# A change to a kernel

A Trainium2 kernel in raw Bass. Each change is traced through the code before it is run; then its result is given, and at the end why.

## The inputs

From the reference program:

~~~python
D_MODEL = 1024
BATCH = 1
SEQ = 1024
DEPTH = 2
RMS_EPS = 1e-5
CONV_WIDTH = 4
MLSTM_HEADS = 4
MLSTM_DH = D_MODEL // (2 * MLSTM_HEADS)
MLSTM_W = MLSTM_HEADS * MLSTM_DH
MLSTM_CHUNK = 64
DIFF_HEADS = 4
DIFF_DH = D_MODEL // (4 * DIFF_HEADS)
DIFF_DV = 2 * DIFF_DH
DIFF_QK_W = DIFF_HEADS * DIFF_DH
DIFF_W = DIFF_HEADS * DIFF_DV
Q_BLOCK = 128
AB_SPLITS = (2 * MLSTM_W, MLSTM_W, MLSTM_W, MLSTM_HEADS, MLSTM_HEADS,
             2 * DIFF_QK_W, 2 * DIFF_QK_W, DIFF_W)
AB_IN = sum(AB_SPLITS)
AB_OUT_IN = MLSTM_W + DIFF_W
SSM_INNER = 2 * D_MODEL
SSM_HEADDIM = 64
SSM_HEADS = SSM_INNER // SSM_HEADDIM
SSM_STATE = 128
SSM_GROUPS = 8
SSM_HPG = SSM_HEADS // SSM_GROUPS
SSM_CONV_CH = SSM_INNER + 2 * SSM_GROUPS * SSM_STATE
SSM_IN = SSM_INNER + SSM_CONV_CH + SSM_HEADS
SSM_CHUNK = 64
D_FF = 4 * D_MODEL
kernel_name = "hybrid_mlstm_diffattn_mamba2"
~~~

The reference program's inputs, by name, type and shape:

~~~text
x: float32 [1, 1024, 1024]
norm_mix_g: float32 [2, 1024]
norm_mlp_g: float32 [2, 1024]
ab_w_in: float32 [1, 1024, 3592]
ab_conv_w: float32 [1, 4, 1024]
ab_conv_b: float32 [1, 1024]
ab_i_bias: float32 [1, 4]
ab_f_bias: float32 [1, 4]
ab_mnorm_g: float32 [1, 512]
ab_lam_q1: float32 [1, 64]
ab_lam_k1: float32 [1, 64]
ab_lam_q2: float32 [1, 64]
ab_lam_k2: float32 [1, 64]
ab_dnorm_g: float32 [1, 512]
ab_w_out: float32 [1, 1024, 1024]
ssm_w_in: float32 [1, 1024, 6176]
ssm_conv_w: float32 [1, 4, 4096]
ssm_conv_b: float32 [1, 4096]
ssm_dt_bias: float32 [1, 32]
ssm_a_log: float32 [1, 32]
ssm_d: float32 [1, 32]
ssm_norm_g: float32 [1, 2048]
ssm_w_out: float32 [1, 2048, 1024]
mlp_w1: float32 [2, 1024, 4096]
mlp_w2: float32 [2, 4096, 1024]
final_g: float32 [1024]
~~~

## The kernel

This version passes the check below. Parts that the changes do not touch are left out, as marked.

~~~python
from contextlib import ExitStack, contextmanager
import numpy as np
import concourse.bass as bass
from concourse import mybir
F32 = mybir.dt.float32
F32R = mybir.dt.float32r
ALU = mybir.AluOpType
ACT = mybir.ActivationFunctionType
AX = mybir.AxisListType
P = 128
HALF = 512
D = 1024
T = 1024
KD = D // P
NC = T // P
# ... lines 16 to 37 left out
class Tally:
# ... lines 39 to 41 left out
    def next(self, sem, by=1):
        key = sem.name
        self.rel[key] = self.rel.get(key, 0) + by
        value = self.base.get(key, 0) + self.rel[key]
        if self.i is not None:
            value = self.i * self.per[key] + value
        return value
    def skip(self, sem, by=1):
        self.rel[sem.name] = self.rel.get(sem.name, 0) + by
    def loop(self, n, body):
        engine, base = self.e, self.base
        for key, v in self.rel.items():
            base[key] = base.get(key, 0) + v
        self.rel, self.e = {}, Silent()
        body(0)
        self.per, self.rel, self.e = self.rel, {}, engine
        with engine.Fori(0, n) as i:
            self.i = i
            body(i)
        for key, v in self.per.items():
            base[key] = base.get(key, 0) + n * v
        self.rel, self.per, self.i = {}, None, None
def trunk(nc, x, norm_mix_g, norm_mlp_g, ab_w_in, ab_conv_w, ab_conv_b, ab_i_bias, ab_f_bias,
# ... lines 65 to 67 left out
    with ExitStack() as ctx:
# ... lines 69 to 72 left out
        X = sb("X", [P, KD, T])
        HH = sb("HH", [P, KD, T], F32R)
        HL = sb("HL", [P, KD, T], F32R)
# ... lines 76 to 81 left out
        gains = sb("gains", [P, 4, KD])
# ... lines 83 to 100 left out
        y_hi, y_lo = z_hi[:, 0:2, :], z_hi[:, 2:4, :]
        gate_hi, gate_lo = (z_hi[:, m, 0:KD * 36].rearrange("p (k n) -> p k n", k=KD) for m in range(2))
# ... lines 103 to 120 left out
        pair = [ctx.enter_context(nc.psum_tensor(f"pair{k}", [P, 2, HALF], F32)) for k in range(4)]
        w_loaded = [sem(f"w_loaded{s}") for s in range(2)]
        w_split = [sem(f"w_split{s}") for s in range(2)]
        unit_done = [sem(f"unit_done{s}") for s in range(2)]
        part_done = [sem(f"part_done{s}") for s in range(4)]
        pair_free = [sem(f"pair_free{s}") for s in range(4)]
        dve_done, act_done, pool_done = (sem(f"{n}_done") for n in ("dve", "act", "pool"))
# ... lines 128 to 130 left out
        turned_done = [sem(f"turned_done{s}") for s in range(2)]
        x_read = [sem(f"x_read{s}") for s in range(2)]
# ... lines 133 to 212 left out
        v_turned = sem("v_turned")
        values_ready = sem("values_ready")
        vd_ready = sem("vd_ready")
        vd_turned = sem("vd_turned")
# ... lines 217 to 225 left out
        y_ready = sem("y_ready")
# ... lines 227 to 236 left out
        def load_unit(t, slot, dst, src):
            t.e.wait_ge(w_split[slot], t.next(w_split[slot]))
            t.e.sem_inc(begun, 1)
            t.e.dma_start(dst, src).then_inc(w_loaded[slot], 16)
        def split_unit(t, slot):
            t.e.wait_ge(w_loaded[slot], t.next(w_loaded[slot], 16))
            t.e.wait_ge(unit_done[slot], t.next(unit_done[slot]))
# ... lines 244 to 246 left out
            t.e.tensor_tensor(w_lo[:, slot, :], w_raw[:, slot, :], w_hi[:, slot, :].bitcast(F32),
                              ALU.subtract).then_inc(w_split[slot], 1)
        def products(t, ps, m, slot, col, rhs_hi, rhs_lo, first, last):
            for w, r in ((w_hi, rhs_hi), (w_hi, rhs_lo), (w_lo, rhs_hi)):
                for n in range(2):
                    ins = t.e.matmul(ps[0:m, n, :], w[:, slot, col:col + m], r[:, n * HALF:(n + 1) * HALF],
                                     start=first and w is w_hi and r is rhs_hi,
                                     stop=last and w is w_lo)
            return ins
        def project(t, slot, ks=range(KD), fresh=False):
            if 0 in ks:
                t.e.wait_ge(w_split[slot], t.next(w_split[slot]))
                t.e.wait_ge(pair_free[slot], t.next(pair_free[slot]))
            for k in ks:
                if fresh:
                    t.e.wait_ge(low_ready, t.next(low_ready))
                ins = products(t, pair[slot], P, slot, k * P, HH[:, k, :], HL[:, k, :], k == 0, k == KD - 1)
            if KD - 1 in ks:
                ins.then_inc(unit_done[slot], 1)
# ... lines 266 to 268 left out
        def sp_x(t):
            def body(i):
                for b in range(2):
                    t.e.wait_ge(x_read[b], t.next(x_read[b]))
                    t.e.dma_start(x_in[:, b, :], x[0, bass.ds(i * 2 * P + b * P, P), :]).then_inc(x_loaded[b], 16)
            t.loop(NC // 2, body)
        def pe_x(t):
            t.e.wait_ge(const_ready, t.next(const_ready))
            def body(i):
                for b in range(2):
                    t.e.wait_ge(x_loaded[b], t.next(x_loaded[b], 16))
                    t.e.wait_ge(pair_free[b], t.next(pair_free[b]))
                    for k in range(KD):
                        ins = t.e.transpose(pair[b][:, k // 4, k % 4 * P:(k % 4 + 1) * P],
                                            x_in[:, b, k * P:(k + 1) * P], ident[:, :])
                    ins.then_inc(turned_done[b], 1)
# ... lines 285 to 298 stand in the diff
            for k in range(KD):
                t.e.wait_ge(x_tile_ready, t.next(x_tile_ready))
                t.e.activation(HH[:, k, :], X[:, k, :], ACT.Copy,
                               scale=gains[:, which, k:k + 1]).then_inc(high_ready, 1)
                t.e.wait_ge(sq_used, t.next(sq_used))
                t.e.activation(squares[:, k % 2, :], X[:, k, :], ACT.Square).then_inc(sq_ready, 1)
            t.e.wait_ge(norm_sum, t.next(norm_sum))
            t.e.activation(R[:, :], flat(pair[3]), ACT.Ln, scale=1.0 / D, bias=eps_col[:, 0:1]).then_inc(act_done, 1)
            t.e.wait_ge(act_done, t.next(act_done))
            t.e.sem_inc(pair_free[3], 1)
            t.e.activation(R[:, :], R[:, :], ACT.Exp, scale=power).then_inc(r_ready, 1)
        def norm_tile(t, which, k):
            t.e.wait_ge(high_ready, t.next(high_ready))
            t.e.scalar_tensor_tensor(out=HL[:, k, :], in0=X[:, k, :], scalar=gains[:, which, k:k + 1],
# ... lines 313 to 322 left out
            if k == KD - 1:
                t.e.sem_inc(sum_ready, 1)
        def add_tile(t, k, p, norm):
            if norm is None:
                t.e.tensor_tensor(X[:, k, :], X[:, k, :], flat(pair[p]), ALU.add).then_inc(pair_free[p], 1)
            else:
                t.e.tensor_tensor(X[:, k, :], X[:, k, :], flat(pair[p]), ALU.add).then_inc(dve_done, 1)
                t.e.wait_ge(dve_done, t.next(dve_done))
                t.e.sem_inc(pair_free[p], 1)
                t.e.sem_inc(x_tile_ready, 1)
                if k > 0:
                    norm_tile(t, norm, k - 1)
                if k == KD - 1:
                    norm_tile(t, norm, k)
        def pe_first_unit(t):
            project(t, 0, fresh=True)
            t.e.wait_ge(sum_ready, t.next(sum_ready))
            t.e.wait_ge(pair_free[3], t.next(pair_free[3]))
            for n in range(2):
                ins = t.e.matmul(pair[3][:, n, :], ones[:, :], square_sum[:, n * HALF:(n + 1) * HALF],
# ... lines 343 to 345 left out
        def sp_mlp(t, l):
            w1 = mlp_w1[l].rearrange("(k p) n -> p k n", p=P)
            w2 = mlp_w2[l].rearrange("(k p) n -> p k n", p=P)
            def body(i):
                for j in range(4):
                    load_unit(t, j % 2, w_raw[:, j % 2, :].rearrange("p (k n) -> p k n", k=KD),
                              w1[:, :, bass.ds(i * FB + j * P, P)])
                for j in range(4):
                    load_unit(t, j % 2, w_raw[:, j % 2, :].rearrange("p (k n) -> p k n", k=4),
                              w2[:, bass.ds(i * 4, 4), j * 2 * P:(j + 1) * 2 * P])
            t.loop(N_FB, body)
        def pool_units(t, n, slots):
            def body(i):
                for s in slots:
                    split_unit(t, s)
            t.loop(n, body)
# ... lines 362 to 365 left out
        def pe_mlp(t):
            def body(i, first):
                for j in range(1 if first else 0, 4):
                    project(t, j % 2)
                for j in range(4):
                    t.e.wait_ge(w_split[j % 2], t.next(w_split[j % 2]))
                    for m, k in Z_IN_TURN if j else Z_LATE:
                        p = mlp_pair(j, m)
                        if k == 0:
                            t.e.wait_ge(pair_free[p], t.next(pair_free[p]))
                        if j == 0 and m == 0:
                            t.e.wait_ge(z_low, t.next(z_low))
                        ins = products(t, pair[p], P, j % 2, k * 2 * P + m * P, z_hi[:, k, :],
                                       z_lo[:, k, :], k == 0, k == 3)
                        if k == 3:
                            ins.then_inc(unit_done[j % 2] if m else part_done[p], 1)
            body(0, True)
            t.loop(N_FB - 1, lambda i: body(i, False))
        def dve_mlp(t, norm):
            t.e.wait_ge(r_ready, t.next(r_ready))
            def body(i, norm):
                for j in range(4):
                    t.e.wait_ge(unit_done[j % 2], t.next(unit_done[j % 2]))
                    t.e.scalar_tensor_tensor(out=z[:, j % 2, :], in0=flat(pair[j % 2]), scalar=0.0, in1=R[:, :],
                                             op0=ALU.max, op1=ALU.mult).then_inc(dve_done, 1)
                    t.e.wait_ge(dve_done, t.next(dve_done))
                    t.e.sem_inc(z_ready, 1)
                    t.e.sem_inc(pair_free[j % 2], 1)
                    t.e.wait_ge(z_high, t.next(z_high))
                    t.e.tensor_tensor(z_lo[:, j, :], z[:, j % 2, :], z_hi[:, j, :].bitcast(F32),
                                      ALU.subtract).then_inc(z_low, 1)
                for j in range(4):
                    for m in range(2):
                        p = mlp_pair(j, m)
                        if m:
                            t.e.wait_ge(unit_done[j % 2], t.next(unit_done[j % 2]))
                        else:
                            t.e.wait_ge(part_done[p], t.next(part_done[p]))
                        add_tile(t, 2 * j + m, p, norm)
            t.loop(N_FB - 1, lambda i: body(i, None))
            body(N_FB - 1, norm)
        def act_mlp(t):
            def body(i):
                for j in range(4):
                    t.e.wait_ge(z_ready, t.next(z_ready))
                    t.e.activation(z[:, j % 2, :], z[:, j % 2, :], ACT.Square).then_inc(act_done, 1)
                    t.e.wait_ge(act_done, t.next(act_done))
                    t.e.activation(z_hi[:, j, :], z[:, j % 2, :], ACT.Copy).then_inc(z_high, 1)
            t.loop(N_FB, body)
# ... lines 415 to 420 left out
        qd, kd, vd = cut(1), cut(2), cut(3).rearrange("p (c e) -> p c e", c=NC)
# ... lines 422 to 425 left out
        o_t = cut(6)
        conv_y, conv_th = cut(7), cut(8)
        mq, mk = cut(9), cut(10)
        v_tok = cut(4).rearrange("p (c e) -> p c e", c=NC)
        kw_tok = cut(12).rearrange("p (c e) -> p c e", c=NC)
        c_all = conv_th.rearrange("p (c e) -> p c e", c=NC)
        h_tok = conv_y.rearrange("p (c e) -> p c e", c=NC)
        o_gate = mk
        hm_t = mq
        gate_raw = cut(13)[:, 0:KD * 36].rearrange("p (k n) -> p k n", k=KD)
        lam_rows = cut(12)[:, 0:4 * AD].rearrange("p (a n) -> p a n", a=4)
        def pair_chunks(p):
            return pair[p][:, :, :].rearrange("p a (c n) -> p (a c) n", n=P)
# ... lines 439 to 465 left out
        def pe_gates(t):
# ... lines 467 to 469 left out
            for k in range(KD):
                for w, r in ((gate_hi, HH), (gate_hi, HL), (gate_lo, HH)):
                    for n in range(2):
                        ins = t.e.matmul(pair[2][0:M, n, :], w[:, k, :], r[:, k, n * HALF:(n + 1) * HALF],
                                         start=(k == 0 and w is gate_hi and r is HH),
                                         stop=(k == KD - 1 and w is gate_lo))
# ... lines 476 to 567 left out
        def act_gates(t):
# ... lines 569 to 572 left out
            t.e.activation(rows_e[f, :], rows_f[f, :], ACT.Abs).then_inc(act_done, 1)
            t.e.wait_ge(act_done, t.next(act_done))
# ... lines 575 to 581 left out
            t.e.activation(row_w[h, :], row_w[h, :], ACT.Exp).then_inc(act_done, 1)
            t.e.wait_ge(act_done, t.next(act_done))
# ... lines 584 to 600 left out
        def halves(qb):
            return (width(qb) + HALF - 1) // HALF
        def pe_scores(t, qb, m):
            t.e.wait_ge(pair_free[2], t.next(pair_free[2]))
            part = slice(m * AD, (m + 1) * AD)
            for n in range(halves(qb)):
                w = min(HALF, width(qb) - n * HALF)
                ins = t.e.matmul(pair[2][:, n, 0:w], qd[part, qb * P:(qb + 1) * P],
                                 kd[part, n * HALF:n * HALF + w], start=True, stop=True)
# ... lines 610 to 620 left out
        def pe_values(t, qb):
            t.e.wait_ge(probs_t_ready, t.next(probs_t_ready))
            for kb in range(qb + 1):
                ins = t.e.matmul(pair[3][:, 1, 0:P], vd[:, kb, :], prob_t[:, kb * P:(kb + 1) * P],
# ... lines 625 to 654 left out
        def act_turned(t, qb, n):
            w = min(HALF, width(qb) - n * HALF)
            t.e.wait_ge(probs_turned, t.next(probs_turned))
            t.e.activation(prob_t[:, n * HALF:n * HALF + w], pair[3][:, 0, 0:w], ACT.Copy).then_inc(probs_t_ready, 1)
        def act_values(t, qb):
            t.e.wait_ge(values_ready, t.next(values_ready))
            t.e.activation(o_t[:, qb * P:(qb + 1) * P], pair[3][:, 1, 0:P], ACT.Copy).then_inc(act_done, 1)
            t.e.wait_ge(act_done, t.next(act_done))
            t.e.sem_inc(pair_free[3], 1)
        def turn(t, p, src):
            t.e.wait_ge(pair_free[p], t.next(pair_free[p]))
            for c in range(NC):
                ins = t.e.transpose(turned(p, c), src(c), ident[:, :])
            return ins
        def scaled(t, out, s, by=1.0):
            t.e.wait_ge(unit_done[s], t.next(unit_done[s]))
# ... lines 671 to 694 left out
        def dve_conv(t, out, y, th, s, w, m, beside=nothing, late=nothing):
            dve_conv_begin(t, s)
            beside()
# ... lines 698 to 709 left out
        def sp_projections(t, i, units):
            w = ab_w_in[0].rearrange("(k p) n -> p k n", p=P)
            for j, c in enumerate(units):
                load_unit(t, j % 2, w_raw[:, j % 2, :].rearrange("p (k n) -> p k n", k=KD),
                          w[:, :, bass.ds(i * P + c, P)])
        def pe_attend(t, beside):
            for qb in range(NC + 1):
                if qb < NC:
                    pe_scores(t, qb, 0)
                if qb >= 1:
                    pe_turn_probs(t, qb - 1, 0)
# ... lines 721 to 726 stand in the diff
                if qb < NC and beside:
# ... lines 728 to 733 stand in the diff
                ins = t.e.matmul(pair[2][:, n, :], ones[:, :], prob[0][0][:, n * HALF:(n + 1) * HALF],
                                 start=True, stop=True)
            ins.then_inc(o_sum, 1)
        def dve_unit(t, j, i):
            if j < 2:
                dve_conv(t, (mq, mk)[j], conv_y, conv_th, j % 2, conv_w, bass.ds(i + j * MH, 1))
                t.e.sem_inc(mqk_ready, 1)
            elif j == 2:
                scaled(t, conv_y, 0)
                t.e.sem_inc(mv_ready, 1)
# ... lines 744 to 746 left out
        def act_unit(t, j, i):
            if j < 2:
                act_conv(t, conv_y, conv_th, conv_w, conv_b, bass.ds(i + j * MH, 1))
        def dve_attend(t, i, beside):
            for qb in range(NC):
                unit = qb // 2 - 1
                col = bass.ds(i + 1 + unit * MH, 1)
                dve_scores(t, qb, 0)
                if beside and qb in (2, 4):
                    dve_conv_begin(t, unit)
                if beside and qb in (3, 5):
                    dve_conv_taps(t, conv_y, conv_w, col, (2,))
                if beside and qb == 6:
# ... lines 760 to 765 stand in the diff
                    dve_conv_silu(t, (mq, mk)[unit], conv_y, conv_th)
                    t.e.sem_inc(mqk_ready, 1)
            if beside:
                dve_unit(t, 3, i + 1)
            for _ in range(2 * halves(NC - 1)):
                t.e.wait_ge(probs_turned, t.next(probs_turned))
            t.e.tensor_scalar(bias_dist, bias_dist, SLOPE, None, ALU.mult).then_inc(dve_done, 1)
            t.e.wait_ge(dve_done, t.next(dve_done))
            t.e.sem_inc(gates_free, 1)
            t.e.wait_ge(o_rstd, t.next(o_rstd))
            t.e.tensor_tensor(o_t, o_t, prob[0][1], ALU.mult).then_inc(o_normed, 1)
            t.e.wait_ge(y_high, t.next(y_high))
            t.e.scalar_tensor_tensor(out=y_lo[:, 1, :], in0=o_t, scalar=dnorm[:, bass.ds(i, 1)],
                                     in1=y_hi[:, 1, :].bitcast(F32), op0=ALU.mult,
                                     op1=ALU.subtract).then_inc(y_ready, 1)
        def act_attend(t, i, beside):
            for qb in range(NC + 1):
# ... lines 783 to 786 left out
                if beside and qb in (2, 4):
                    act_conv_tap(t, conv_y, conv_w, conv_b, bass.ds(i + 1 + (qb // 2 - 1) * MH, 1))
                if beside and qb in (3, 5):
                    act_conv_tanh(t, conv_y, conv_th)
# ... lines 791 to 796 left out
            t.e.activation(prob[0][0], o_t, ACT.Square).then_inc(o_squared, 1)
            t.e.wait_ge(o_sum, t.next(o_sum))
            t.e.activation(prob[0][1], flat(pair[2]), ACT.Ln, scale=1.0 / DH, bias=eps_col[:, 0:1]).then_inc(act_done, 1)
            t.e.wait_ge(act_done, t.next(act_done))
# ... lines 801 to 803 left out
            t.e.activation(y_hi[:, 1, :], o_t, ACT.Copy, scale=dnorm[:, bass.ds(i, 1)]).then_inc(y_high, 1)
# ... lines 805 to 808 left out
            t.e.dma_start(inter, ab_rows[1, bass.ds(i, 1), :].to_broadcast([P, T])).then_inc(gates_here, 16)
        def sp_out(t, i):
            wo = ab_w_out[0].rearrange("(a r) n -> r a n", a=2)
            for j in range(2):
                load_unit(t, j, w_raw[:, j, :].rearrange("p (a n) -> p a n", a=2),
                          wo[bass.ds(i * P, P), :, j * HALF:(j + 1) * HALF])
        def pe_out(t, j):
            t.e.wait_ge(w_split[j], t.next(w_split[j]))
            for m in range(4):
                p = 2 + m % 2
                t.e.wait_ge(pair_free[p], t.next(pair_free[p]))
# ... lines 820 to 825 stand in the diff
                if m == 3:
                    t.e.wait_ge(unit_done[j], t.next(unit_done[j]))
                else:
                    t.e.wait_ge(part_done[p], t.next(part_done[p]))
                add_tile(t, 4 * j + m, p, norm)
# ... lines 831 to 838 stand in the diff
            for c in range(NC):
                ins = t.e.matmul(turned(3, c), mk[:, c * P:(c + 1) * P], mq[:, c * P:(c + 1) * P],
                                 start=True, stop=True)
            ins.then_inc(qk_done, 1)
            t.e.wait_ge(kw_ready, t.next(kw_ready))
            t.e.wait_ge(v_tok_ready, t.next(v_tok_ready))
            t.e.wait_ge(pair_free[2], t.next(pair_free[2]))
            for c in range(NC - 1):
                t.e.matmul(turned(2, c), kw_tok[:, c, :], v_tok[:, c, :], start=True, stop=True)
                ins = t.e.matmul(pair[2][:, 1, 3 * P + c:3 * P + c + 1], kw_tok[:, c, :], ones[:, 0:1],
                                 start=True, stop=True)
            ins.then_inc(state_parts, 1)
            project(t, 1)
            if out:
                t.e.wait_ge(y_ready, t.next(y_ready, 2))
                pe_out(t, 0)
# ... lines 855 to 858 left out
            for c in range(NC):
                w = gate_w[:, c * P:(c + 1) * P]
                q = mq[:, c * P:(c + 1) * P]
                t.e.matmul(turned(3, c), w, v_tok[:, c, :], start=True, stop=(c == 0))
                if c > 0:
                    t.e.matmul(turned(3, c), q, c_all[:, c, :], start=False, stop=True)
                ins = t.e.matmul(pair[2][:, 0, c:c + 1], w, ones[:, 0:1], start=True, stop=(c == 0))
                if c > 0:
                    ins = t.e.matmul(pair[2][:, 0, c:c + 1], q, n_all[:, c:c + 1], start=False, stop=True)
            ins.then_inc(num_ready, 1)
            if out:
                pe_out(t, 1)
            project(t, 0)
# ... lines 872 to 878 stand in the diff
            t.e.tensor_tensor(chunks(gate_w), chunks(gate_w), g_col.to_broadcast([P, NC, P]), ALU.add).then_inc(dve_done, 1)
            t.e.wait_ge(dve_done, t.next(dve_done))
            t.e.scalar_tensor_tensor(out=chunks(gate_w), in0=chunks(gate_w), scalar=0.0,
                                     in1=causal[:, :, :].to_broadcast([P, NC, P]), op0=ALU.min,
                                     op1=ALU.add).then_inc(decay_ready, 1)
            t.e.wait_ge(k_turned, t.next(k_turned))
            t.e.tensor_tensor(kw_tok, pair_chunks(3), gate_cols[:, 1, :, bass.ds(i, 1)].to_broadcast([P, NC, P]),
                              ALU.mult).then_inc(dve_done, 1)
            t.e.wait_ge(dve_done, t.next(dve_done))
            t.e.sem_inc(pair_free[3], 1)
# ... lines 889 to 930 left out
            t.e.tensor_tensor(h_tok, pair_chunks(3),
# ... lines 932 to 939 left out
            t.e.tensor_reduce(den[:, 2, :], kw_tok, AX.X, ALU.add).then_inc(h_squared, 1)
# ... lines 941 to 945 left out
            scaled(t, o_t, 0)
# ... lines 947 to 949 left out
            t.e.scalar_tensor_tensor(out=hm_t, in0=o_gate, scalar=1.0, in1=flat(pair[3]), op0=ALU.add,
                                     op1=ALU.mult).then_inc(dve_done, 1)
            t.e.wait_ge(dve_done, t.next(dve_done))
            t.e.sem_inc(pair_free[3], 1)
            t.e.sem_inc(hm_ready, 1)
            t.e.wait_ge(y_high, t.next(y_high))
            t.e.scalar_tensor_tensor(out=y_lo[:, 0, :], in0=hm_t, scalar=mnorm[:, bass.ds(i, 1)],
                                     in1=y_hi[:, 0, :].bitcast(F32), op0=ALU.mult,
                                     op1=ALU.subtract).then_inc(y_ready, 1)
        def act_mlstm(t, i):
# ... lines 960 to 968 stand in the diff
            t.e.wait_ge(k_turned, t.next(k_turned))
            t.e.activation(o_gate, conv_in[:, 3:3 + T], ACT.Tanh, scale=0.5).then_inc(mo_tanh, 1)
            t.e.wait_ge(h_squared, t.next(h_squared))
            t.e.activation(den[:, 3, :], den[:, 2, :], ACT.Ln, scale=1.0 / DH, bias=eps_col[:, 0:1]).then_inc(act_done, 1)
            t.e.wait_ge(act_done, t.next(act_done))
            t.e.activation(den[:, 3, :], den[:, 3, :], ACT.Exp, scale=-0.5).then_inc(h_rstd, 1)
# ... lines 975 to 983 stand in the diff
            t.e.wait_ge(rows_made, t.next(rows_made, 2))
            t.e.dma_start(ab_rows[0], neg_g[0:MH, :]).then_inc(rows_kept, 16)
            t.e.dma_start(ab_rows[1], inter_row[0:MH, :]).then_inc(rows_kept, 16)
            t.e.wait_ge(rows_kept, t.next(rows_kept, 32))
            sp_gate_rows(t, 0)
            w = ab_w_in[0].rearrange("(k p) n -> p k n", p=P)
            for s, c in ((1, C_DK), (0, C_DV)):
                load_unit(t, s, w_raw[:, s, :].rearrange("p (k n) -> p k n", k=KD), w[:, :, c:c + P])
            def body(i):
                sp_projections(t, i + 1, U_MLSTM)
                w = ab_w_in[0].rearrange("(k p) n -> p k n", p=P)
                for j, c in enumerate((C_DQ, C_DK)):
                    load_unit(t, j, w_raw[:, j, :].rearrange("p (k n) -> p k n", k=KD), w[:, :, bass.ds((i + 1) * P + c, P)])
                    if j == 0:
                        sp_gate_rows(t, i + 1)
                sp_out(t, i)
                load_unit(t, 0, w_raw[:, 0, :].rearrange("p (k n) -> p k n", k=KD), w[:, :, bass.ds((i + 1) * P + C_DV, P)])
            t.loop(MH - 1, body)
# ... lines 1002 to 1007 left out
                split_unit(t, s)
        def pe_ab(t):
            for j in range(1, 5):
                project(t, j % 2)
            pe_gate_cols(t)
            pe_mlstm(t, False)
            def body(i):
                t.e.wait_ge(qk_ready, t.next(qk_ready))
                pe_attend(t, True)
                pe_mlstm(t, True)
# ... lines 1018 to 1026 stand in the diff
            def body(i):
                dve_attend(t, i, True)
# ... lines 1029 to 1034 stand in the diff
            act_mlstm(t, 0)
            def body(i):
                act_attend(t, i, True)
                act_mlstm(t, i + 1)
            t.loop(MH - 1, body)
            act_attend(t, MH - 1, False)
        C_Z, C_X, C_B, C_C = 0, INNER, 2 * INNER, 2 * INNER + G * NS
        C_DT = C_C + G * NS
        M_B, M_C = INNER // P, INNER // P + G
        c_t, b_t = cut(0), cut(1)
        x_t = [cut(2), cut(3)]
# ... lines 1046 to 1057 left out
        dt_raw = cut(9)[:, 0:KD * SH].rearrange("p (k n) -> p k n", k=KD)
        def sp_ssm_small(t):
            w = ssm_w_in[0].rearrange("(k p) n -> p k n", p=P)
            col = dict(allow_slow_non_contiguous=True)
            t.skip(resid_ready, max(ssm_at - 1, 0))
# ... lines 1063 to 1074 left out
        def pe_steps(t):
            t.e.wait_ge(gate_split, t.next(gate_split))
            t.e.wait_ge(pair_free[2], t.next(pair_free[2]))
            for k in range(KD):
                for w, r in ((gate_hi, HH), (gate_hi, HL), (gate_lo, HH)):
                    for n in range(2):
                        ins = t.e.matmul(pair[2][0:SH, n, :], w[:, k, 0:SH], r[:, k, n * HALF:(n + 1) * HALF],
                                         start=(k == 0 and w is gate_hi and r is HH),
                                         stop=(k == KD - 1 and w is gate_lo))
            ins.then_inc(gates_done, 1)
        def pe_step_cols(t):
            t.e.wait_ge(rows_turn, t.next(rows_turn))
            t.e.wait_ge(pair_free[3], t.next(pair_free[3]))
            for q, row in enumerate((dt_row, a_row, wa_row)):
                for c in range(NC):
                    at = q * NC * SH + c * SH
                    ins = t.e.transpose(pair[3][:, at // HALF, at % HALF:at % HALF + SH], row[0:SH, c * P:(c + 1) * P],
# ... lines 1092 to 1151 left out
        def act_steps(t):
# ... lines 1153 to 1156 left out
            t.e.activation(u_row[h, :], dt_row[h, :], ACT.Abs).then_inc(act_done, 1)
            t.e.wait_ge(act_done, t.next(act_done))
            t.e.activation(u_row[h, :], u_row[h, :], ACT.Exp, scale=-1.0).then_inc(act_done, 1)
            t.e.wait_ge(act_done, t.next(act_done))
# ... lines 1161 to 1166 left out
            t.e.activation(wa_row[h, :], wa_row[h, :], ACT.Exp).then_inc(act_done, 1)
            t.e.wait_ge(act_done, t.next(act_done))
            t.e.sem_inc(rows_turn, 1)
            t.e.activation(ea_row[h, :], a_row[h, :], ACT.Exp).then_inc(act_done, 1)
            t.e.wait_ge(act_done, t.next(act_done))
            t.e.sem_inc(ea_ready, 1)
            t.e.sem_inc(srows_made, 1)
        def sp_ssm(t):
            w = ssm_w_in[0].rearrange("(k p) n -> p k n", p=P)
            wo = ssm_w_out[0].rearrange("(q a p) n -> q p a n", a=2, p=P)
            def unit(s, at):
                load_unit(t, s, w_raw[:, s, :].rearrange("p (k n) -> p k n", k=KD), w[:, :, at])
            def out_unit(i, j):
                load_unit(t, j, w_raw[:, j, :].rearrange("p (a n) -> p a n", a=2),
                          wo[bass.ds(i, 1), :, :, j * HALF:(j + 1) * HALF].rearrange("q p a n -> (q p) a n"))
# ... lines 1182 to 1225 left out
            t.loop(G - 2, lambda i: group(i + 1, True, True))
# ... lines 1227 to 1236 left out
        def pe_ssm_out(t, j):
            t.e.wait_ge(w_split[j], t.next(w_split[j]))
            for m, p in enumerate(OUT_PAIRS[j]):
                t.e.wait_ge(pair_free[p], t.next(pair_free[p]))
                for k in range(2):
                    ins = products(t, pair[p], P, j, k * HALF + m * P, y_hi[:, k, :], y_lo[:, k, :], k == 0, k == 1)
                ins.then_inc(unit_done[j] if m == 3 else part_done[p], 1)
        def dve_ssm_out(t, j, lo, hi, norm=None):
            for m in range(lo, hi):
                p = OUT_PAIRS[j][m]
                if m == 3:
                    t.e.wait_ge(unit_done[j], t.next(unit_done[j]))
                else:
                    t.e.wait_ge(part_done[p], t.next(part_done[p]))
                add_tile(t, 4 * j + m, p, norm)
        def pe_ssm(t):
# ... lines 1253 to 1268 left out
            def group(out, more):
                project(t, 0)
                project(t, 1)
                if not out:
                    pe_step_cols(t)
                t.e.wait_ge(bc_ready, t.next(bc_ready, 2))
                turn(t, 2, lambda c: b_t[:, c * P:(c + 1) * P]).then_inc(b_turned, 1)
                t.e.wait_ge(pair_free[3], t.next(pair_free[3]))
                for c in range(NC):
                    ins = t.e.matmul(turned(3, c), b_t[:, c * P:(c + 1) * P], c_t[:, c * P:(c + 1) * P],
                                     start=True, stop=True)
                ins.then_inc(cb_done, 1)
                t.e.wait_ge(x_ready, t.next(x_ready))
                turn(t, 2, lambda c: x_t[0][:, c * P:(c + 1) * P]).then_inc(x_turned, 1)
# ... lines 1283 to 1291 stand in the diff
                    t.e.wait_ge(pair_free[2 + m], t.next(pair_free[2 + m]))
                    for c in range(NC - 1):
# ... lines 1294 to 1300 stand in the diff
                y(1)
                if more:
                    project(t, 0)
                t.e.wait_ge(y_squares, t.next(y_squares))
                t.e.wait_ge(pair_free[2], t.next(pair_free[2]))
                for n in range(2):
                    ins = t.e.matmul(pair[2][:, n, :], ones[:, :], z_t[0][:, n * HALF:(n + 1) * HALF],
                                     start=True, stop=True)
                ins.then_inc(y_sum, 1)
                if more:
                    project(t, 1)
            project(t, 1)
            group(False, True)
            t.loop(G - 2, lambda i: group(True, True))
            group(True, False)
            t.e.wait_ge(y_ready, t.next(y_ready, 2))
            pe_ssm_out(t, 0)
            pe_ssm_out(t, 1)
        def dve_ssm(t, norm):
            def conv(out, s, m, beside=nothing, late=nothing):
                dve_conv(t, out, ssm_y, ssm_th, s, sconv_w, m, beside, late)
            def group(i, out, more):
# ... lines 1323 to 1329 left out
                def times_dt(m):
                    t.e.wait_ge(x_turned, t.next(x_turned))
                    t.e.tensor_tensor(x_dt[:, :, m * P:(m + 1) * P].rearrange("p c (r e) -> p c r e", r=2),
                                      pair_chunks(2).rearrange("p c (r e) -> p c r e", r=2),
# ... lines 1334 to 1364 left out
                t.e.scalar_tensor_tensor(out=chunks(cb), in0=causal[:, :, :].to_broadcast([P, NC, P]), scalar=0.0,
                                         in1=pair_chunks(3), op0=ALU.is_ge, op1=ALU.mult).then_inc(dve_done, 1)
# ... lines 1367 to 1426 left out
                def low(m):
                    t.e.wait_ge(y_high, t.next(y_high))
                    t.e.scalar_tensor_tensor(out=y_lo[:, m, :], in0=y_t[m], scalar=snorm[:, bass.ds(i * 2 + m, 1)],
                                             in1=y_hi[:, m, :].bitcast(F32), op0=ALU.mult,
                                             op1=ALU.subtract).then_inc(y_ready, 1)
# ... lines 1432 to 1438 left out
            t.loop(G - 2, lambda i: group(i + 1, True, True))
# ... lines 1440 to 1442 left out
        def act_ssm(t):
            def conv(m):
                act_conv(t, ssm_y, ssm_th, sconv_w, sconv_b, m)
            def decays(i, r):
                m = r % 2
                t.e.wait_ge(mix_here[m], t.next(mix_here[m], 16))
                for c in range(NC):
                    part = slice(c * P, (c + 1) * P)
                    t.e.activation(mix[m][:, part], mix[m][:, part], ACT.Relu, scale=-1.0,
                                   bias=step_cols[:, 1, c, bass.ds(i * HPG + r, 1)]).then_inc(act_done, 1)
                t.e.wait_ge(act_done, t.next(act_done, NC))
                t.e.activation(mix[m], mix[m], ACT.Exp, scale=-1.0).then_inc(decay_exp, 1)
            def group(i, more):
                conv(bass.ds(i * 2, 1))
                t.e.wait_ge(b_turned, t.next(b_turned))
                t.e.activation(b_tok, pair_chunks(2), ACT.Copy).then_inc(act_done, 1)
                t.e.wait_ge(act_done, t.next(act_done))
# ... lines 1460 to 1476 left out
                t.e.activation(z_t[1], flat(pair[2]), ACT.Ln, scale=1.0 / GW, bias=eps_col[:, 0:1]).then_inc(act_done, 1)
                t.e.wait_ge(act_done, t.next(act_done))
                t.e.sem_inc(pair_free[2], 1)
                t.e.activation(z_t[1], z_t[1], ACT.Exp, scale=-0.5).then_inc(y_rstd, 1)
                for m in range(2):
                    t.e.wait_ge(y_normed, t.next(y_normed))
                    t.e.activation(y_hi[:, m, :], y_t[m], ACT.Copy, scale=snorm[:, bass.ds(i * 2 + m, 1)]).then_inc(y_high, 1)
# ... lines 1484 to 1486 left out
            t.loop(G - 2, lambda i: group(i + 1, True))
# ... lines 1488 to 1491 left out
        def pe_final(t):
            t.e.wait_ge(resid_ready, t.next(resid_ready))
            for c in range(NC):
                b = c % 4
                t.e.wait_ge(pair_free[b], t.next(pair_free[b]))
                for k in range(KD):
                    ins = t.e.transpose(pair[b][:, k // 4, k % 4 * P:(k % 4 + 1) * P],
                                        X[:, k, c * P:(c + 1) * P], ident[:, :])
                ins.then_inc(turned_done[c % 2], 1)
        def act_final(t):
            for c in range(NC):
                b = c % 4
                t.e.wait_ge(turned_done[c % 2], t.next(turned_done[c % 2]))
                t.e.activation(sq_out[:, c % 2, :], pair[b][:, :, :].rearrange("p a n -> p (a n)"), ACT.Square,
                               accum_out=ss[:, c:c + 1]).then_inc(act_done, 1)
                t.e.wait_ge(act_done, t.next(act_done))
                t.e.activation(rstd[:, c:c + 1], ss[:, c:c + 1], ACT.Ln, scale=1.0 / D,
                               bias=eps_col[:, 0:1]).then_inc(act_done, 1)
                t.e.wait_ge(act_done, t.next(act_done))
# ... lines 1511 to 1535 left out
        def _(sp):
# ... lines 1537 to 1546 left out
            t.skip(resid_ready, n_phases - 1 - (max(ssm_at - 1, 0) + 1 if "ssm" in phases else 0))
            sp_final(t)
        @block.gpsimd
        def _(pool):
# ... lines 1551 to 1563 left out
            for s in range(2):
                pool.sem_inc(w_split[s], 1)
                pool.sem_inc(unit_done[s], 1)
                pool.sem_inc(x_read[s], 1)
# ... lines 1568 to 1582 left out
        def _(pe):
            t = Tally(pe)
            for s in range(2):
                t.skip(w_split[s])
# ... lines 1587 to 1597 left out
            t.skip(resid_ready, n_phases)
# ... lines 1599 to 1615 left out
                    act_gates(t)
                    act_ab(t)
                if ph == "ssm":
                    act_steps(t)
                    act_ssm(t)
                if ph[:3] == "mlp":
                    act_mlp(t)
            act_final(t)
        @block.vector
        def _(dve):
            t = Tally(dve)
# ... lines 1627 to 1632 stand in the diff
            t.e.sem_inc(x_tile_ready, KD)
            for k in range(KD):
                norm_tile(t, which[phases[0]], k)
            for n, ph in enumerate(phases):
                norm = which[phases[n + 1]] if n + 1 < n_phases else None
                if ph == "ab":
                    dve_gates(t)
                    t.e.wait_ge(rows_kept, t.next(rows_kept, 32))
                    dve_ab(t, norm)
                if ph == "ssm":
                    dve_steps(t)
# ... lines 1644 to 1667 left out
~~~

## The check

Each version is built for the chip and then run in the instruction-level simulator with its race detector on. The run must end, and the outputs must be finite and agree with the reference within bounds. A version can fail by a data race, a semaphore race, a deadlock, NaN or inf, wrong values, a read of memory that it has not written, or a refusal by the build. The simulator fills memory that was never written with NaN and refuses most reads of bytes that still belong to an earlier tile.

## Change 1, to the kernel above

~~~diff
--- before.py
+++ after.py
@@ -285,14 +285,23 @@
             t.loop(NC // 2, body)
         def act_x(t):
             def body(i):
-                for b in range(2):
-                    t.e.wait_ge(turned_done[b], t.next(turned_done[b]))
-                    t.e.sem_inc(x_read[b], 1)
-                    t.e.activation(X[:, :, bass.ds(i * 2 * P + b * P, P)],
-                                   pair[b][:, :, :].rearrange("p a (c n) -> p (a c) n", n=P),
-                                   ACT.Copy).then_inc(pair_free[b], 1)
+                t.e.wait_ge(turned_done[0], t.next(turned_done[0]))
+                t.e.sem_inc(x_read[0], 1)
+                t.e.activation(X[:, :, bass.ds(i * 2 * P, P)],
+                               pair[0][:, :, :].rearrange("p a (c n) -> p (a c) n", n=P),
+                               ACT.Copy).then_inc(pair_free[0], 1)
             t.loop(NC // 2, body)
+            t.skip(turned_done[1], NC // 2)
             t.e.drain().then_inc(resid_ready, 1)
+        def dve_x(t):
+            def body(i):
+                t.e.wait_ge(turned_done[1], t.next(turned_done[1]))
+                t.e.sem_inc(x_read[1], 1)
+                t.e.tensor_copy(X[:, :, bass.ds(i * 2 * P + P, P)],
+                                pair[1][:, :, :].rearrange("p a (c n) -> p (a c) n", n=P)).then_inc(dve_done, 1)
+                t.e.wait_ge(dve_done, t.next(dve_done))
+                t.e.sem_inc(pair_free[1], 1)
+            t.loop(NC // 2, body)
         squares = cut(0, 2).rearrange("p (b n) -> p b n", b=2)
         square_sum = cut(2)
         def act_norm(t, which, power=-0.5):
@@ -721,6 +730,8 @@
                 if qb < NC:
                     if beside:
                         project(t, qb // 2 % 2, range(4 * (qb % 2), 4 * (qb % 2) + 2))
+                    elif 1 <= qb <= EARLY:
+                        pe_out_early(t, qb - 1)
                     pe_scores(t, qb, 1)
                 if qb >= 1 and halves(qb - 1) > 1:
                     pe_turn_probs(t, qb - 1, 1)
@@ -728,6 +739,7 @@
                     project(t, qb // 2 % 2, range(4 * (qb % 2) + 2, 4 * (qb % 2) + 4))
                 if qb >= 1:
                     pe_values(t, qb - 1)
+        def pe_head_sum(t):
             t.e.wait_ge(o_squared, t.next(o_squared))
             t.e.wait_ge(pair_free[2], t.next(pair_free[2]))
             for n in range(2):
@@ -760,6 +772,8 @@
                     dve_unit(t, 2, i + 1)
                 dve_scores(t, qb, 1)
                 dve_probs(t, qb)
+                if not beside and 1 <= qb <= EARLY:
+                    dve_out_early(t, qb - 1)
                 if beside and qb in (2, 4):
                     dve_conv_taps(t, conv_y, conv_w, col, (0, 1))
                 if beside and qb in (3, 5):
@@ -820,6 +834,24 @@
                 for k in range(2):
                     ins = products(t, pair[p], P, j, k * HALF + m * P, y_hi[:, k, :], y_lo[:, k, :], k == 0, k == 1)
                 ins.then_inc(unit_done[j] if m == 3 else part_done[p], 1)
+        EARLY = 6
+        def pe_out_early(t, k):
+            j, m = k // 4, k % 4
+            if m == 0:
+                t.e.wait_ge(w_split[j], t.next(w_split[j]))
+            if k == 0:
+                t.e.wait_ge(y_ready, t.next(y_ready))
+            t.e.wait_ge(pair_free[k % 2], t.next(pair_free[k % 2]))
+            products(t, pair[k % 2], P, j, m * P, y_hi[:, 0, :], y_lo[:, 0, :], True, True).then_inc(part_done[k % 2], 1)
+        def dve_out_early(t, k):
+            t.e.wait_ge(part_done[k % 2], t.next(part_done[k % 2]))
+            add_tile(t, k, k % 2, None)
+        def pe_out_late(t, j):
+            for m in range(4):
+                p = 2 + m % 2
+                t.e.wait_ge(pair_free[p], t.next(pair_free[p]))
+                ins = products(t, pair[p], P, j, HALF + m * P, y_hi[:, 1, :], y_lo[:, 1, :], True, True)
+                ins.then_inc(unit_done[j] if m == 3 else part_done[p], 1)
         def dve_out(t, j, ms=range(4), norm=None):
             for m in ms:
                 p = 2 + m % 2
@@ -831,8 +863,10 @@
         def pe_mlstm(t, out):
             t.e.wait_ge(mqk_ready, t.next(mqk_ready, 2))
             turn(t, 3, lambda c: mk[:, c * P:(c + 1) * P]).then_inc(k_turned, 1)
+            if out:
+                pe_head_sum(t)
             t.e.wait_ge(mv_ready, t.next(mv_ready))
-            turn(t, 2, lambda c: conv_y[:, c * P:(c + 1) * P]).then_inc(v_turned, 1)
+            turn(t, 1, lambda c: conv_y[:, c * P:(c + 1) * P]).then_inc(v_turned, 1)
             if out:
                 project(t, 0)
             t.e.wait_ge(pair_free[3], t.next(pair_free[3]))
@@ -872,7 +906,7 @@
             t.e.wait_ge(h_ready, t.next(h_ready))
             turn(t, 3, lambda c: h_tok[:, c, :]).then_inc(h_turned, 1)
             t.e.wait_ge(vd_ready, t.next(vd_ready))
-            turn(t, 2, lambda c: o_t[:, c * P:(c + 1) * P]).then_inc(vd_turned, 1)
+            turn(t, 1, lambda c: o_t[:, c * P:(c + 1) * P]).then_inc(vd_turned, 1)
         def dve_mlstm(t, i, out):
             t.e.wait_ge(gates_here, t.next(gates_here, 32))
             g_col = gate_cols[:, 0, :, bass.ds(i, 1)]
@@ -960,9 +994,9 @@
             t.e.wait_ge(decay_ready, t.next(decay_ready))
             t.e.activation(gate_w, gate_w, ACT.Exp).then_inc(decay_exp, 1)
             t.e.wait_ge(v_turned, t.next(v_turned))
-            t.e.activation(v_tok, pair_chunks(2), ACT.Copy).then_inc(act_done, 1)
+            t.e.activation(v_tok, pair_chunks(1), ACT.Copy).then_inc(act_done, 1)
             t.e.wait_ge(act_done, t.next(act_done))
-            t.e.sem_inc(pair_free[2], 1)
+            t.e.sem_inc(pair_free[1], 1)
             t.e.sem_inc(v_tok_ready, 1)
             t.e.wait_ge(mo_ready, t.next(mo_ready))
             t.e.wait_ge(qk_done, t.next(qk_done))
@@ -975,9 +1009,9 @@
             t.e.wait_ge(hm_ready, t.next(hm_ready))
             t.e.activation(y_hi[:, 0, :], hm_t, ACT.Copy, scale=mnorm[:, bass.ds(i, 1)]).then_inc(y_high, 1)
             t.e.wait_ge(vd_turned, t.next(vd_turned))
-            t.e.activation(vd, pair_chunks(2), ACT.Copy).then_inc(act_done, 1)
+            t.e.activation(vd, pair_chunks(1), ACT.Copy).then_inc(act_done, 1)
             t.e.wait_ge(act_done, t.next(act_done))
-            t.e.sem_inc(pair_free[2], 1)
+            t.e.sem_inc(pair_free[1], 1)
         U_MLSTM = (C_MQ, C_MK, C_MV, C_MO)
         def sp_ab(t):
             sp_projections(t, 0, U_MLSTM + (C_DQ,))
@@ -1018,9 +1052,12 @@
             t.loop(MH - 1, body)
             t.e.wait_ge(qk_ready, t.next(qk_ready))
             pe_attend(t, False)
-            t.e.wait_ge(y_ready, t.next(y_ready, 2))
-            pe_out(t, 0)
-            pe_out(t, 1)
+            pe_head_sum(t)
+            for k in range(EARLY, KD):
+                pe_out_early(t, k)
+            t.e.wait_ge(y_ready, t.next(y_ready))
+            pe_out_late(t, 0)
+            pe_out_late(t, 1)
         def dve_ab(t, norm):
             t.e.wait_ge(dist_ready, t.next(dist_ready))
             dve_mlstm(t, 0, False)
@@ -1029,6 +1066,8 @@
                 dve_mlstm(t, i + 1, True)
             t.loop(MH - 1, body)
             dve_attend(t, MH - 1, False)
+            for k in range(EARLY, KD):
+                dve_out_early(t, k)
             dve_out(t, 0, norm=norm)
             dve_out(t, 1, norm=norm)
         def act_ab(t):
@@ -1283,9 +1322,14 @@
                 if out:
                     t.e.wait_ge(y_ready, t.next(y_ready, 2))
                     pe_ssm_out(t, 0)
+                else:
+                    project(t, 1)
                 t.e.wait_ge(x_ready, t.next(x_ready))
                 turn(t, 2, lambda c: x_t[1][:, c * P:(c + 1) * P]).then_inc(x_turned, 1)
-                project(t, 1)
+                if out:
+                    project(t, 1)
+                else:
+                    project(t, 0, range(4))
                 t.e.wait_ge(b_tok_ready, t.next(b_tok_ready))
                 t.e.wait_ge(xw_ready, t.next(xw_ready))
                 for m in range(2):
@@ -1294,7 +1338,10 @@
                         ins = t.e.matmul(turned(2 + m, c), b_tok[:, c, :], x_w[:, c, m * P:(m + 1) * P],
                                          start=True, stop=True)
                     ins.then_inc(state_parts, 1)
-                project(t, 0)
+                if out:
+                    project(t, 0)
+                else:
+                    project(t, 0, range(4, KD))
                 y(0)
                 if out:
                     pe_ssm_out(t, 1)
@@ -1627,6 +1674,7 @@
             for s in range(2):
                 t.skip(unit_done[s])
             t.e.wait_ge(const_ready, t.next(const_ready))
+            dve_x(t)
             t.e.wait_ge(small_loaded, t.next(small_loaded, 64))
             which = {"ab": 0, "ssm": 1, "mlp0": 2, "mlp1": 3}
             t.e.wait_ge(resid_ready, t.next(resid_ready))
~~~

### Trace

1. Hunks, in order.
 - `act_x` keeps pair 0 and `x_read[0]`, and skips 4 on `turned_done[1]`. New `dve_x` copies pair 1 into the odd 128-column blocks of `X`, using `x_read[1]`, `dve_done` and `pair_free[1]`.
 - `pe_attend` without `beside` calls `pe_out_early` at qb 1..6.
 - `pe_head_sum` becomes its own function (pair 2, `o_squared`, `o_sum`).
 - `dve_attend` calls `dve_out_early` at qb 1..6.
 - New helpers: `EARLY = 6`, `pe_out_early`, `dve_out_early`, `pe_out_late` (pairs 0/1, then 2/3).
 - `pe_mlstm`: head sum after the k turn; the v and vd turns move from pair 2 to pair 1.
 - `act_mlstm`: both evacuations and frees move to pair 1.
 - `pe_ab` and `dve_ab`: new tail.
 - `pe_ssm`, first group: `project(t, 1)` earlier, `project(t, 0)` in two halves.
 - DVE block: `dve_x(t)` after `const_ready`.

2. `dve_x` counts. NC = 8, so 4 trips. Trip 0 waits for `turned_done[1]` at 1, trip 3 at 4. `Tally.loop` rehearses the body, so `per` holds 1 for `turned_done[1]` and `dve_done`, and the base advances by 4. ACT's `t.skip(turned_done[1], NC // 2)` also adds 4, so `act_final` first waits for 5 on that semaphore. PE's trip i needs `pair_free[1]` at 1+i, and the DVE supplies one per trip after `wait_ge(dve_done...)`. `x_read[1]` rises only after the transposes that read the buffer. The counts agree.

3. Does `resid_ready` still prove that all of `X` is written? ACT's drain now covers only the even blocks. The DVE finishes its own copies, then waits for `resid_ready`, and only then issues `sem_inc(x_tile_ready, KD)`. ACT's `HH` and `squares` work waits for `x_tile_ready`, so both writers are covered. The printed PE block skips `resid_ready` by `n_phases`. SP's skips total `max(ssm_at - 1, 0)`, one wait in the ssm part, and the rest up to `n_phases - 1`; with ab and mlp0 ahead of ssm that wait does not rely on the first increment alone. Pool's lines are left out.

4. Legality of the copy: VectorE reads fp32 PSUM and writes fp32 SBUF, [128, 8, 128] on both sides, one PSUM input. Pair 1 and pair 0 are different banks, so ACT and DVE run without a bank collision.

5. v turn on pair 1. PE takes `pair_free[1]` inside `turn`. In the loop, the preceding owner is the MO projection at qb 6 and 7, slot 1. The DVE frees it in `dve_unit(t, 3, i + 1)`, which stands before its wait for `o_rstd`. Could moving the head sum form a cycle? PE first needs two `mqk_ready`, both issued in the DVE's qb loop before that wait, and `pair_free[3]`, which ACT gives after `act_values`. Then comes `pe_head_sum`, which releases ACT and afterwards the DVE. No cycle.

6. Next owner of pair 1 is DK, `project(t, 1)`. PE has already waited for `v_tok_ready`, which ACT issues just after `sem_inc(pair_free[1], 1)`. For head 0 the unit-3 evacuation is in left-out lines. `dve_mlstm` is shared by all heads and the loop runs unit 3 ahead of it, which fits an evacuation before it.

7. vd turn: pair 1 must be freed from DK. The printed end of `dve_mlstm`, after `scaled(t, o_t, 0)`, shows no DK work, apart from three left-out lines. PE's `project(t, 1)` at the next qb 2, or `pe_out_early(1)`, then takes ACT's free. `pe_values` reads `vd` only after `probs_t_ready`, issued by ACT after its own `act_done` wait on `vd`. On pair 2 one wait and one free vanish per turn, so its ledger stays level: ACT frees the head sum, then the state products take it.

8. Early output products, by hand. k=0 at qb 1: waits `w_split[0]`, one `y_ready`, `pair_free[0]`. That `y_ready` is head 3's `y_lo[:, 0, :]`, issued in `dve_mlstm` before `dve_attend`; the DVE's wait for `y_high` there covers `y_hi`. k=2 at qb 3 needs pair 0 from the DVE's add of k=0 at its qb 1. k=4 waits `w_split[1]`. k=5 at qb 6, pair 1. k=6 and 7 follow `pe_head_sum`.
 Columns are `m * P` for a=0 and `HALF + m * P` for a=1, the layout of `sp_out`. Each call has `first=True, last=True`, so each of the two banks gets one start. Sum per tile: head half a=0 plus a=1, added once each.

9. Release of weights: early products increment only `part_done`; `unit_done[j]` comes from the late m=3. So slots 0 and 1 stay intact until both halves are read. SP's post-loop lines are left out, but besides its load the split of slot 0 needs only `unit_done[0]` from DV.

10. DVE side of the tail. It leaves `dve_attend` once `o_rstd` and `y_high` are met; both follow `pe_head_sum`. Then k=6, 7, then `dve_out`. PE's late m=0 needs `pair_free[2]` from ACT's head-sum release and m=1 needs `pair_free[3]` from `act_values`. No mutual wait.

11. Is X[:, 6, :] safe between early and late adds? The early add increments `pair_free[0]`, which nobody awaits before the late add of tile 6. In between, however, tiles 0..5 each run `then_inc(dve_done, 1)` and wait for it. The Trainium skill's vector page calls one intervening DVE op enough to remove the stale read, and the tensor page gives VectorE a strict FIFO queue. A later op's awaited completion thus covers the earlier add. Tiles 0..5 are ordered also through PE's reuse of pairs 0/1. It holds, though it is the thinnest ordering.

12. SSM first group. The early `project(t, 1)` needs the x1 evacuation, which the conv's beginning supplies; it does not need `x_turned` for x1. `project(t, 0, range(4))` takes `w_split[0]` and `pair_free[0]` once, because `0 in ks`; the second half starts with k=4, so no restart, and increments `unit_done[0]` at k=7. Between them only pairs 2 and 3 are written, so pair 0's accumulation is untouched. Slot order stays 1, then 0. Whether SP puts some wait between those two loads is left out.

13. Weighing. No printed line yields a failure. Riskiest new access is the read of all of `X` after `resid_ready` covers only ACT's half; `sem_inc(x_tile_ready, KD)` behind the DVE's own `dve_done` waits closes it. Remaining doubt lies in unseen SP and Pool order. The forecast is a pass.

Verdict before the run: it passes the check (chance of passing: 84 in 100).

### Result

The version passed the check.

## Why change 1 passed

A near version failed with a data race:

~~~text
PsumBankConflict: PSUM bank conflict (core 0): Activation READ(pair1) and the earlier PE WRITE(pair1) both use PSUM bank 2, partitions 0-31, and nothing orders them: the earlier instruction is PE instruction #12652 and engine Activation is only synchronized with PE instructions through #12648.
Prior Instruction I-6573 :  PE Matmult out=[dt.float32@pair1_set+384:[[1024, 128], [1, 128]]] in=[dt.float32@ident_set:[[128, 128], [1, 128]], dt.float32@X_set+3200:[[8192, 128], [1, 128]]] start_tensor_calc=True stop_tensor_calc=True is_transpose=True tile_size=(128, 128) tile_position=(0, 0) 
[cut]
~~~

From that version to this one:

~~~diff
--- before.py
+++ after.py
@@ -292,4 +292,5 @@
                                ACT.Copy).then_inc(pair_free[0], 1)
             t.loop(NC // 2, body)
+            t.skip(turned_done[1], NC // 2)
             t.e.drain().then_inc(resid_ready, 1)
         def dve_x(t):
~~~

`turned_done[1]` is shared by two phases. PE raises it four times in `pe_x` and four more times in `pe_final`. The change gives the first four waits to `dve_x`, yet ACT waits on the same semaphore again in `act_final`. Each engine's `Tally` counts only its own waits, so ACT must account for the four it no longer makes. `t.skip(turned_done[1], NC // 2)` does so, and ACT's waits for c = 1, 3, 5, 7 ask for 5, 6, 7, 8.

The near version lacks only that line. Its waits ask for 1, 2, 3, 4, all already met by the input phase, so ACT's square may read pair 1 while PE still transposes into it. The message fits. `X_set+3200` is 3 * 1024 + 128, hence k = 3, c = 1, and `pair1_set+384` is its slot. ACT is ordered only through PE #12648, likely the last transpose of c = 0, and #12652 is the fourth after it. Bank 2 is the first of pair 1.

The count rule comes from the code and the missing order from the message. The PSUM skill page says an ACT read beside a TensorE write in one bank and quadrant is a collision. The near version on a chip was not run.

The DVE's half of `X` is kept by its `dve_done` waits, which stand before `sem_inc(x_tile_ready, KD)`.

The trace in hindsight. Step 2 decided it: the skip "also adds 4, so `act_final` first waits for 5", which is the very point where the near version broke. Step 13 names another access, the DVE's half of `X`, as the riskiest; its closure holds too. Step 5 rests on the left-out j = 3 part of `dve_unit`. Steps 6 and 7 infer evacuations of pair 1 from left-out lines, and steps 3, 9 and 12 leave SP or Pool order open. The pass settles those doubts for the simulator only. Step 11's FIFO argument for tiles 6 and 7 was accepted by its race detector.

To carry over. When a loop's waits on a semaphore move to another engine, check whether the old engine waits on that semaphore again later, and recount the value it then asks for; a missing skip lets it pass on the earlier phase's increments.
